# A change to a kernel

A Trainium2 kernel in raw Bass. Each change is traced through the code before it is run; then its result is given, and at the end why.

## The inputs

From the reference program:

~~~python
D_MODEL = 1024
BATCH = 1
SEQ = 1024
DEPTH = 1
DEC_BATCH = 8
DEC_SEQ = 1
PAST_LEN = 8192
PAGE_SIZE = 128
D_MLSTM = D_MODEL // 2
N_HEADS = 4
DK = D_MLSTM // N_HEADS
DV = DK
CHUNK = 128
D_CONV = D_MODEL - D_MLSTM
CONV_W = 31
D_IN = 4 * D_MLSTM + 2 * N_HEADS + 2 * D_CONV
N_GROUPS = 4
EXP_PER_GROUP = 8
N_EXPERTS = N_GROUPS * EXP_PER_GROUP
TOP_K = 2
D_EXPERT = 256
EPS = 1e-6
kernel_name = "hymba_mlstm_conformer_hiermoe_step"
_drawn_inputs = setup_inputs
def setup_inputs(seed: int = 0) -> dict:
    key = jax.random.key(seed)
    ks = jax.random.split(key, 32)
    f32 = jnp.float32
    def nrm(k, shape, scale):
        return jax.random.normal(k, shape, f32) * scale
    return {
        "x_prompt": nrm(ks[0], (BATCH, SEQ, D_MODEL), 1.0),
        "x_sample": nrm(ks[1], (DEC_BATCH, DEC_SEQ, D_MODEL), 1.0),
        "c_prompt": nrm(ks[2], (BATCH, D_MODEL), 1.0),
        "c_sample": nrm(ks[3], (DEC_BATCH, D_MODEL), 1.0),
        "state_mlstm_C": nrm(ks[4], (DEPTH, DEC_BATCH, N_HEADS, DK, DV), 0.1),
        "state_mlstm_n": nrm(ks[5], (DEPTH, DEC_BATCH, N_HEADS, DK), 0.1),
        "state_mlstm_m": nrm(ks[6], (DEPTH, DEC_BATCH, N_HEADS), 1.0),
        "cache_conv": nrm(ks[7], (DEPTH, DEC_BATCH, CONV_W - 1, D_CONV), 0.5),
        "w_ada": nrm(ks[8], (DEPTH, D_MODEL, 6 * D_MODEL), 0.5 * D_MODEL ** -0.5),
        "b_ada": nrm(ks[9], (DEPTH, 6 * D_MODEL), 0.02),
        "norm1_g": 1.0 + nrm(ks[10], (DEPTH, D_MODEL), 0.05),
        "w_in": nrm(ks[11], (DEPTH, D_MODEL, D_IN), D_MODEL ** -0.5),
        "b_igate": nrm(ks[12], (DEPTH, N_HEADS), 0.1),
        "b_fgate": 3.0 + nrm(ks[13], (DEPTH, N_HEADS), 0.5),
        "mh_norm_g": 1.0 + nrm(ks[14], (DEPTH, N_HEADS, DV), 0.05),
        "w_dw": nrm(ks[15], (DEPTH, CONV_W, 1, D_CONV), CONV_W ** -0.5),
        "b_dw": nrm(ks[16], (DEPTH, D_CONV), 0.02),
        "conv_ln_g": 1.0 + nrm(ks[17], (DEPTH, D_CONV), 0.05),
        "conv_ln_b": nrm(ks[18], (DEPTH, D_CONV), 0.02),
        "w_out": nrm(ks[19], (DEPTH, D_MODEL, D_MODEL), D_MODEL ** -0.5),
        "norm2_g": 1.0 + nrm(ks[20], (DEPTH, D_MODEL), 0.05),
        "w_grp_router": nrm(ks[21], (DEPTH, D_MODEL, N_GROUPS), D_MODEL ** -0.5),
        "b_grp_router": nrm(ks[22], (DEPTH, N_GROUPS), 0.01),
        "w_exp_router": nrm(ks[23], (DEPTH, D_MODEL, N_EXPERTS), D_MODEL ** -0.5),
        "b_exp_router": nrm(ks[24], (DEPTH, N_EXPERTS), 0.01),
        "w_gate": nrm(ks[25], (DEPTH, N_EXPERTS, D_MODEL, D_EXPERT), D_MODEL ** -0.5),
        "w_up": nrm(ks[26], (DEPTH, N_EXPERTS, D_MODEL, D_EXPERT), D_MODEL ** -0.5),
        "w_down": nrm(ks[27], (DEPTH, N_EXPERTS, D_EXPERT, D_MODEL), D_EXPERT ** -0.5),
        "final_g": 1.0 + nrm(ks[28], (D_MODEL,), 0.05),
    }
def setup_inputs(seed=0):
    import zlib
    import numpy as np
    out = dict(_drawn_inputs(seed))
    spreads = {}
    factors = {'mh_norm_g': 5.838,
     'b_dw': 6.632,
     'conv_ln_g': 6.049,
     'conv_ln_b': 8.0,
     'norm2_g': 3.067,
     'b_grp_router': 8.0,
     'b_exp_router': 8.0}
    for name, (base, spread) in spreads.items():
        noise = np.random.default_rng([zlib.crc32(name.encode()), seed]).standard_normal(out[name].shape)
        drawn = base * np.exp(spread * noise) if base else spread * noise
        out[name] = __import__('jax').numpy.asarray(drawn.astype(out[name].dtype))
    for name, factor in factors.items():
        out[name] = (out[name] * factor).astype(out[name].dtype)
    return out
~~~

## The kernel

This version passes the check below. Parts that the changes do not touch are left out, as marked.

~~~python
from contextlib import ExitStack
import concourse.bass as bass
from concourse import mybir
F32 = mybir.dt.float32
F32R = mybir.dt.float32r
BF16 = mybir.dt.bfloat16
I32 = mybir.dt.int32
ALU = mybir.AluOpType
ACT = mybir.ActivationFunctionType
AXX = mybir.AxisListType.X
P = 128
D = 1024
KD = D // P
T = 1024
NC_ = T // P
S = 8
NT = NC_ + 1
NTOK = T + S
TW = NTOK // 3
H = 4
DH = 128
CB = 4
CW = 31
PAD = CW - 1
ZW = PAD + T + S
SC = PAD + T
# ... lines 27 to 31 left out
U0, GB0, Q0, K0, V0, O0 = 0, 4, 8, 12, 16, 20
NZ = 24
# ... lines 34 to 40 left out
LNEXP = "natural_log_exp_and_others"
# ... lines 42 to 47 left out
AG = 2048
NAG = 6 * D // AG
MB = 6 * D // P
STEPS = {
    "PE": (
        "c9T_ps vT_ps gates_ps rowsT_ps cT_ps tails_ps cmean_ps mean_ps sumsq_ps n0T_ps vtok_ps "
# ... lines 54 to 63 stand in the diff
}
STEP = {name: (engine, n + 1) for engine, names in STEPS.items() for n, name in enumerate(names.split())}
class Chain:
    def __init__(self, eng, sem):
        self.eng, self.sem, self.n = eng, sem, 0
    def __call__(self, ins):
# ... lines 70 to 73 left out
    def last(self, ins):
        self.n += 1
        ins.then_inc(self.sem, 1)
        return ins
    def wait(self):
        self.eng.wait_ge(self.sem, self.n)
def build(nc, x_prompt, x_sample, c_prompt, c_sample, C0, n0, m0, cache, w_ada, b_ada, norm1_g, w_in,
# ... lines 81 to 90 left out
    with ExitStack() as ctx:
        sems = {}
        def sem(name):
            if name not in sems:
                sems[name] = ctx.enter_context(nc.semaphore(name))
            return sems[name]
        def step(name):
            return sem("steps_" + STEP[name][0])
        def after(name):
            return STEP[name][1]
# ... lines 101 to 103 left out
        def mark():
            marks_used[0] += 1
            return marks[0:1, marks_used[0] - 1:marks_used[0]]
        def sb(scope, name, shape, dt=F32):
            return scope.enter_context(nc.sbuf_tensor(name, shape, dt))
        def both(scope, raw, lo, shape):
            place = ExitStack()
            first = sb(place, raw, shape)
# ... lines 112 to 114 left out
        ps = ctx.enter_context(nc.psum_tensor("ps", [P, 8, 512], F32))
        marks = sb(ctx, "marks", [1, 64])
        ident = sb(ctx, "ident", [P, P])
        ones = sb(ctx, "ones", [P, P])
# ... lines 119 to 121 left out
        epst = sb(ctx, "epst", [P, 1])
# ... lines 123 to 150 left out
        csq = sb(st1, "csq", [P, CB, S])
# ... lines 152 to 191 left out
        bcv = sb(st1, "bcv", [P, 3, D])
        sm = sb(st1, "sm", [P, 12, S * H])
# ... lines 194 to 207 left out
        h2 = sb(st1, "h2", [P, D])
        h2T = sb(st1, "h2T", [P, KD, P])
        crstd = sb(st1, "crstd", [P, NTOK])
# ... lines 211 to 265 left out
        def store_tile(sp, t):
# ... lines 267 to 269 left out
            sp.dma_start(h2_dram[t * P:t * P + rows[t], :], h2[0:rows[t], :]).then_inc(sem("h2_out"), 16)
        def bc(ap, n):
            return ap.broadcast_to([P, H, n])
        def hb(ap):
            return ap.rearrange("p (h b) -> p h b", h=H)
        MEAN, YB, BB = 6, 6, (6, 0)
        cT = z[:, O0 + 2, 0:CB * S * CW].rearrange("p (k b w) -> p k b w", k=CB, b=S)
        cprod = z[:, O0 + 3, 0:CB * S * CW].rearrange("p (k b w) -> p k b w", k=CB, b=S)
# ... lines 278 to 283 stand in the diff
            return ident[0:n, h:h + 1].broadcast_to([n, P])
        def gate_rows(dve, chain):
            dve.wait_ge(sem("gates_ready"), 2)
            dve.wait_ge(step("softplus_ready"), after("softplus_ready"))
            chain(dve.scalar_tensor_tensor(out=gf[:, :], in0=gf[:, :], scalar=0.0, in1=gt[:, :], op0=ALU.min,
                                           op1=ALU.subtract))
            chain.last(dve.tensor_tensor_scan(mrow[:, 0:T], gf[:, 0:T], gi[:, 0:T], 0.0, ALU.add, ALU.max))
# ... lines 291 to 296 left out
            chain(dve.tensor_copy(mprev[:, 1:NC_], mrow[:, P - 1:T - 1:P]))
            chain(dve.tensor_tensor(negM[:, :], brow[:, 0:T], mrow[:, 0:T], ALU.subtract))
            chain.last(dve.tensor_tensor(rows_[0:H, :].rearrange("h (c t) -> h c t", c=NC_),
                                         negM[:, :].rearrange("h (c t) -> h c t", c=NC_),
                                         mprev[:, :].rearrange("h (c o) -> h c o", o=1).broadcast_to([H, NC_, P]), ALU.add))
            chain(dve.tensor_tensor(gt[:, 0:T], gi[:, 0:T], brow[:, 0:T], ALU.subtract))
            chain.last(dve.tensor_copy(rows_[32:32 + H, :], gt[:, 0:T]))
            chain.last(dve.tensor_copy(rows_[64:64 + H, :], mrow[:, 0:T]))
            dve.wait_ge(sem("late_in"), 64)
            chain(dve.tensor_tensor(srow[:, 1, :], gf[:, T:NTOK], m0t[:, :], ALU.add))
            chain(dve.tensor_tensor(mrow[:, T:NTOK], srow[:, 1, :], gi[:, T:NTOK], ALU.max))
            chain.last(dve.tensor_tensor(srow[:, 1, :], srow[:, 1, :], mrow[:, T:NTOK], ALU.subtract))
            chain.last(dve.tensor_tensor(srow[:, 0, :], gi[:, T:NTOK], mrow[:, T:NTOK], ALU.subtract))
            chain.last(dve.tensor_scalar(srow[:, 2, :], mrow[:, T:NTOK], -1.0, None, ALU.mult))
            chain.wait()
            dve.memset(mark(), 0.0).then_inc(step("rows_in"), 1)
        def act_rest(act, chain):
# ... lines 314 to 332 stand in the diff
                act.activation(out, ps[0:n, BB[k]:BB[k] + 2, :].rearrange("p b n -> p (b n)"), ACT.Copy)\
                   .then_inc(sem("bcv_ready"), 1)
            def c0_scale(c):
                for b in (2 * c - 2, 2 * c - 1):
                    for h in range(H):
                        act.activation(c0(b, h), c0(b, h), ACT.Copy, scale=sB[:, h, 1, b:b + 1])\
                           .then_inc(sem("c0_scaled"), 1)
            def tile_stats(i, n):
                act.wait_ge(sem("x2_ready"), i + 1)
                b = i % 2
                over = z[0:n, K0:O0, PAD + min(i, NC_ - 1) * P:PAD + (min(i, NC_ - 1) + 1) * P]
                chain(act.activation(over, x2[0:n, b, :].rearrange("p (k n) -> p k n", k=KD), ACT.Square,
                                     accum_out=ssq[0:n, b, 0:1]))
                chain(act.activation(ssq[0:n, b, 1:2], ssq[0:n, b, 0:1], ACT.Ln, bias=epst[0:n, :], scale=1.0 / D))
                act.activation(ssq[0:n, b, 1:2], ssq[0:n, b, 1:2], ACT.Exp, scale=-0.5).then_inc(sem("rstd_ready"), 1)
# ... lines 348 to 361 left out
            def values(c):
# ... lines 363 to 365 left out
                act.activation(vaug[:, :, 0:DH], ps[:, 3, :].rearrange("p (h d) -> p h d", h=H), ACT.Copy)\
                   .then_inc(sem("vaug_ready"), 1)
            def from_state(c):
                act.wait_ge(sem("n2_ps"), c + 1)
                if c:
                    act.wait_ge(sem("num_ready"), c)
                for h in range(H):
                    act.activation(n2s[:, h, :], ps[:, h // 2, (h % 2) * VA:(h % 2) * VA + VA], ACT.Copy,
                                   scale=rowsT[:, c, h:h + 1]).then_inc(sem("n2_ready"), 1)
            def head_rstd(c):
# ... lines 376 to 401 stand in the diff
                    chain(act.activation(sm[:, 8, :], ps[:, 5, 0:S * H], ACT.Ln, bias=epst[:, :], scale=1.0 / DH))
                    act.activation(sm[:, 8, :], sm[:, 8, :], ACT.Exp, scale=-0.5).then_inc(step("srstd_ready"), 1)
                if c <= 4:
                    c0_scale(c)
                from_state(c)
                tile_stats(c - 1, P)
            tile_h2T(NC_ - 3, P)
            broadcast(1, 0, bcs(0))
            head_rstd(NC_ - 1)
            broadcast(1, 1, bcs(1))
            broadcast(1, 2, bcs(2))
# ... lines 413 to 418 left out
        def rows_turned(dve, chain):
# ... lines 420 to 426 left out
            dve.memset(mark(), 0.0).then_inc(step("sB_ready"), 1)
        def centre(dve, a, b, src):
            zc = z[:, GB0:GB0 + CB, :]
# ... lines 430 to 432 left out
        def sample_conv(dve, chain):
# ... lines 434 to 440 left out
            dve.memset(mark(), 0.0).then_inc(step("cT_copied"), 1)
            for b in range(CB):
                chain.last(dve.tensor_tensor(cprod[:, b, :, :], cT[:, b, :, :],
                                             wdT[:, b:b + 1, :].broadcast_to([P, S, CW]), ALU.mult))
            chain.wait()
            chain(dve.tensor_reduce(zs, cprod[:, :, :, :], AXX, ALU.add))
            chain(dve.tensor_tensor(zs, zs, vT[:, VB:VB + CB].rearrange("p (b o) -> p b o", o=1).broadcast_to([P, CB, S]), ALU.add))
            dve.memset(mark(), 0.0).then_inc(step("conv_sum"), 1)
        def out_gate(dve, chain, h):
            dve.wait_ge(sem("z_evac"), 2 + O0 + h + 1)
            chain.last(dve.tensor_scalar(z[:, O0 + h, PAD:ZW], z[:, O0 + h, PAD:ZW], vT[:, VM + h:VM + h + 1], None, ALU.mult))
        def dve_rest(dve, chain):
            def signal(name):
                chain.wait()
                dve.memset(mark(), 0.0).then_inc(step(name) if name in STEP else sem(name), 1)
            zc = z[:, GB0:GB0 + CB, :]
            dve.wait_ge(step("mean_ps"), after("mean_ps"))
            for k in range(2):
# ... lines 459 to 465 stand in the diff
            signal("caug_ready")
            out_gate(dve, chain, 3)
            chain.last(dve.memset(oh[:, :, :, :], 0.0))
            chain.last(dve.memset(posc[:, :, :], 0.0))
            chain.last(dve.memset(mx[:, :, :], 0.0))
            chain.last(dve.memset(steps[:, 0:1], 0.0))
            chain.last(dve.memset(left[:, :], float(NOTOK)))
            q, k, v = (z[:, o:o + H, SC:ZW] for o in (Q0, K0, V0))
            w_, ai, em = (sB[:, :, f, :] for f in range(3))
            def sample_norm():
                dve.wait_ge(step("n0T_ps"), after("n0T_ps"))
                n0v = ps[:, 0, 0:S * H].rearrange("p (b h) -> p h b", h=H)
                chain.last(dve.tensor_tensor(hb(sm[:, 0, :]), q, k, ALU.mult))
                chain.last(dve.tensor_tensor(hb(sm[:, 1, :]), n0v, q, ALU.mult))
                chain.last(dve.tensor_copy(hb(sm[:, 2, :]), n0v))
                chain(dve.scalar_tensor_tensor(out=hb(sm[:, 9, :]), in0=k, scalar=QK, in1=w_, op0=ALU.mult, op1=ALU.mult))
                chain(dve.tensor_tensor(hb(sm[:, 10, :]), hb(sm[:, 2, :]), ai, ALU.mult))
                chain(dve.tensor_tensor(sm[:, 11, :].rearrange("p (b h) -> p h b", h=H), hb(sm[:, 10, :]),
                                        hb(sm[:, 9, :]), ALU.add))
                signal("snew_ready")
            def sample_heads():
                dve.wait_ge(step("qc_ps"), after("qc_ps"))
                dots = ps[:, 5, 64:128].rearrange("p (f h b) -> p f h b", f=2, h=H)
# ... lines 489 to 495 stand in the diff
                                               op0=ALU.mult, op1=ALU.max))
                chain(dve.tensor_tensor(hb(sm[:, 4, :]), hb(sm[:, 4, :]), em, ALU.max))
                chain.last(dve.reciprocal(sm[:, 5, :], sm[:, 4, :]))
                chain(dve.tensor_tensor(sm[:, 6, :], sm[:, 6, :], sm[:, 7, :], ALU.add))
                chain(dve.tensor_tensor(sm[:, 6, :], sm[:, 6, :], sm[:, 5, :], ALU.mult))
                signal("sh_ready")
            def sample_centre():
                dve.wait_ge(step("smean_ps"), after("smean_ps"))
                chain(dve.scalar_tensor_tensor(out=sm[:, 6, :], in0=ps[:, 5, 0:32], scalar=-1.0 / DH, in1=sm[:, 6, :],
                                               op0=ALU.mult, op1=ALU.add))
                chain(dve.tensor_tensor(sm[:, 7, :], sm[:, 6, :], sm[:, 6, :], ALU.mult))
                signal("ssq_ready")
            def sample_feats():
                dve.wait_ge(step("srstd_ready"), after("srstd_ready"))
                chain(dve.tensor_tensor(sm[:, 6, :], sm[:, 6, :], sm[:, 8, :], ALU.mult))
# ... lines 511 to 521 left out
            def tile_x2(i, n):
# ... lines 523 to 526 left out
                if i == 0:
                    dve.wait_ge(sem("bcv_ready"), 3)
                elif i == NC_:
                    dve.wait_ge(sem("bcv_ready"), 6)
# ... lines 531 to 543 left out
            def slot_read(k):
# ... lines 545 to 562 left out
                dve.memset(mark(), 0.0).then_inc(sem("slot_read"), 1)
# ... lines 564 to 593 left out
            def scores(c):
# ... lines 595 to 602 left out
                    dve.wait_ge(sem("kv_ps"), c)
                dve.scalar_tensor_tensor(out=kw[:, :, :], in0=ps[:, 2, :].rearrange("p (h t) -> p h t", h=H), scalar=QK,
                                         in1=bc(wx[:, :, P - 1:P], DH), op0=ALU.mult, op1=ALU.mult).then_inc(sem("kw_ready"), 1)
            def state(c):
                dve.wait_ge(sem("kv_ps"), c + 1)
                for h in range(H):
# ... lines 609 to 620 stand in the diff
                chain(dve.tensor_tensor(lst[:, 0, :], lst[:, 0, :], rowsT[:, c, 64:64 + H], ALU.max))
                chain(dve.reciprocal(lst[:, 1, :], lst[:, 0, :]))
                if c:
                    dve.wait_ge(sem("hT_ps"), c)
                chain(dve.tensor_tensor(hn[:, :, :], num[:, :, 0:DH],
                                        bc(lst[:, 1, :].rearrange("p (h o) -> p h o", o=1), DH), ALU.mult))
                for h in range(H):
                    chain.last(dve.bn_stats(bst[:, h, :], hn[:, h, :]))
                chain.wait()
                for h in range(H):
                    chain.last(dve.bn_aggr(bag[:, h, :], bst[:, h, :]))
                signal("var_ready")
                chain(dve.tensor_tensor(hn[:, :, :], hn[:, :, :], bc(bag[:, :, 0:1], DH), ALU.subtract))
            def head_scale(c):
                dve.wait_ge(sem("hrstd_ready"), c + 1)
                dve.tensor_tensor(hn[:, :, :], hn[:, :, :], bc(lst[:, 3, :].rearrange("p (h o) -> p h o", o=1), DH),
                                  ALU.mult).then_inc(sem("hn_ready"), 1)
            def feats(c):
                zo = z[:, O0:O0 + H, PAD + c * P:PAD + (c + 1) * P]
# ... lines 640 to 667 stand in the diff
                if c >= 3:
                    slot_read(c - 3)
                if c >= 2:
                    tile_h2(c - 2, P)
                if c >= 3:
# ... lines 673 to 678 stand in the diff
            head_scale(NC_ - 1)
            feats(NC_ - 1)
            slot_read(NC_ - 3)
            tile_h2(NC_ - 2, P)
            routed(NC_ - 3)
# ... lines 684 to 704 left out
        def channel_sums(pe, out, rhs):
            for b in range(CB):
                mm = pe.matmul(out, ones[:, :], rhs(b), start=(b == 0), stop=(b == CB - 1))
            return mm
        def conv_tails(pe):
            pe.wait_ge(step("cT_copied"), after("cT_copied"))
            for b in range(CB):
                mm = pe.transpose(ps[0:PAD + S, 7, b * P:(b + 1) * P], z[:, U0 + b, T:ZW], ident[:, :])
            mm.then_inc(step("tails_ps"), 1)
            pe.wait_ge(step("conv_sum"), after("conv_sum"))
            channel_sums(pe, ps[:, 6, 0:S], lambda b: z[:, GB0 + b, SC:ZW]).then_inc(step("cmean_ps"), 1)
        def conv_mean(pe):
            pe.wait_ge(step("csum_ready"), after("csum_ready"))
            pe.wait_ge(sem("tails_ready"), 1)
            for k in range(2):
                mm = pe.matmul(ps[:, MEAN + k, :], ones[:, :], z[:, U0, 512 * k:512 * (k + 1)], start=True, stop=True)
# ... lines 721 to 730 stand in the diff
                for q in range(KD):
                    if k == 0:
                        rows_in_ = src[:, at + q, 0:1].broadcast_to([P, P])
                        mm = pe.transpose(ps[:, BB[0] + q // 4, (q % 4) * P:(q % 4 + 1) * P], rows_in_, ident[:, :])
                    else:
                        mm = pe.transpose(ps[0:S, BB[1] + q // 4, (q % 4) * P:(q % 4 + 1) * P], src[:, at + q, 1:9], ident[:, :])
                mm.then_inc(sem("bcv_ps"), 1)
            def inputs(c):
                tok = slice(PAD + c * P, PAD + (c + 1) * P)
                pe.matmul(ps[:, 1, :], identb[:, :], causal[:, :].rearrange("p (o n) -> p o n", o=1).broadcast_to([P, H, P]),
                          start=True, stop=False, skip_group_check=True)
                for h in range(H):
                    mm = pe.matmul(ps[:, 1, h * P:(h + 1) * P], on_all(h, H), negM[:, c * P:(c + 1) * P], start=False,
                                   stop=(h == H - 1), skip_group_check=True)
# ... lines 745 to 750 left out
                if c == 0:
                    pe.wait_ge(sem("z_evac"), NZ + 2)
# ... lines 753 to 769 left out
            def state(c):
                pe.wait_ge(sem("vaug_ready"), c + 1)
                pe.wait_ge(sem("kw_ready"), c + 1)
                for h in range(H):
                    mm = pe.matmul(ps[:, 2 + h // 2, (h % 2) * VA:(h % 2) * VA + VA], kw[:, h, :], vaug[:, h, :],
                                   start=True, stop=True)
                mm.then_inc(sem("kv_ps"), 1)
            def numerator(c):
                for h in range(H):
                    mm = pe.matmul(ps[:, 4 + h // 2, (h % 2) * VA:(h % 2) * VA + VA], sT[:, h, :], vaug[:, h, :],
                                   start=True, stop=True)
                mm.then_inc(sem("num_ps"), 1)
            def heads_turned(c):
                pe.wait_ge(sem("hn_ready"), c + 1)
                for h in range(H):
                    mm = pe.transpose(ps[:, 4, h * P:(h + 1) * P], hn[:, h, :], ident[:, :])
                mm.then_inc(sem("hT_ps"), 1)
# ... lines 787 to 794 left out
            def out_conv(i):
                if i == 0:
                    pe.wait_ge(sem("wout_in"), 32)
                    pe.wait_ge(step("conv_done"), after("conv_done"))
                    pe.wait_ge(sem("bcv_ready"), 3)
# ... lines 800 to 840 left out
            def slot(k):
# ... lines 842 to 846 left out
                    mm = rank(k - 1, rows[k - 1])
                if k == NT:
                    mm = counts()
                if k >= 2:
                    mm = listed(k - 2, rows[k - 2])
# ... lines 852 to 896 stand in the diff
                    pe.transpose(ps[0:S * H, 5, 128:128 + DH], sm[:, 11, :], ident[:, :]).then_inc(step("nnew_ps"), 1)
                    pe.matmul(ps[:, 5, 0:32], ones[:, :], sm[:, 7, :], start=True, stop=True).then_inc(step("svar_ps"), 1)
# ... lines 899 to 904 stand in the diff
                    pe.wait_ge(step("ssq_ready"), after("ssq_ready"))
                elif c == 2:
                    pe.wait_ge(step("srstd_ready"), after("srstd_ready"))
                else:
                    pe.wait_ge(sem("slot_read"), c - 2)
                numerator(c)
# ... lines 911 to 920 left out
            pe.wait_ge(sem("bcv_ready"), 4)
# ... lines 922 to 925 left out
            pe.wait_ge(sem("bcv_ready"), 5)
# ... lines 927 to 929 left out
            pe.wait_ge(step("feats_ready"), after("feats_ready"))
            pe.wait_ge(sem("bcv_ready"), 6)
# ... lines 932 to 953 left out
        def moe_loads(sp):
# ... lines 955 to 961 left out
            sp.dma_start(fgb[:, :], final_g.rearrange("(o n) -> o n", o=1).broadcast_to([P, D])).then_inc(sem("fg_in"), 16)
# ... lines 963 to 1012 left out
        def moe_pool(pool, chain):
            pool.wait_ge(step("mlstm_done"), after("mlstm_done"))
            pool.memset(xg[:, :, :], 0.0).then_inc(sem("xg_zero"), 1)
            def gather(b, at):
                pool.indirect_dma_start(out=xg[:, b, :], out_offset=None, in_=h2_dram,
                                        in_offset=bass.IndirectOffsetOnAxis(ap=at, axis=0),
                                        bounds_check=NTOK - 1, oob_is_err=False).then_inc(sem(f"xg_in{b}"), 16)
# ... lines 1020 to 1023 left out
            def scatter(b, at):
                pool.indirect_dma_start(out=ye_dram, in_=ysb[:, b, :], in_offset=None,
                                        out_offset=bass.IndirectOffsetOnAxis(ap=at, axis=0),
                                        bounds_check=2 * NTOK - 1, oob_is_err=False).then_inc(sem(f"ye_out{b}"), 16)
# ... lines 1028 to 1041 left out
            def late_scatter(e, b, passes, free):
# ... lines 1043 to 1046 left out
                pool.tensor_tensor(passed[0:1, 1:2], ones[0:1, 0:1], ones[0:1, 0:1], ALU.add).then_inc(sem("scur_ready"), 1)
# ... lines 1048 to 1050 left out
            with pool.Fori(QUADS, QUADS + MORE) as r:
                with pool.If(nq + QUADS > r):
                    for q in range(NS):
# ... lines 1054 to 1057 left out
                        pool.tensor_tensor(passed[0:1, 0:1], ones[0:1, 0:1], ones[0:1, 0:1], ALU.add)                            .then_inc(sem("gcur_ready"), 1)
# ... lines 1059 to 1068 left out
        def moe_act(act, chain):
            def e_hi(e, s, turn, free):
                if free is not None:
                    act.wait_ge(sem("gu_ps"), free)
                for i in range(2):
                    act.wait_ge(sem(f"{'gu'[i]}_in{s}"), turn)
                    act.activation(ehi[:, s % 2, i, :, :], eraw[:, s, i, :, :], ACT.Copy).then_inc(sem("ehi_ready"), 1)
            def d_hi(e, s, turn, free):
# ... lines 1077 to 1079 left out
                act.activation(dhi[:, s % 2, :, :], draw[:, s, :, :], ACT.Copy).then_inc(sem("dhi_ready"), 1)
# ... lines 1081 to 1145 left out
            def weighted(i):
# ... lines 1147 to 1151 left out
                act.activation(ps[0:m, 2 * b:2 * b + 2, :].rearrange("p a n -> p (a n)"), y12[0:m, t, 0, :], ACT.Copy,
                               scale=wts[0:m, 0, t:t + 1]).then_inc(sem("ya_ready"), 1)
            def scaled(i):
# ... lines 1155 to 1157 left out
                act.activation(of[0:m, t, :], of[0:m, t, :], ACT.Copy, scale=ssq[0:m, b, 1:2]).then_inc(sem("of_ready"), 1)
            act.wait_ge(sem("g2b_ready"), 2)
            weighted(0)
            for i, t in enumerate(FINAL):
# ... lines 1162 to 1167 left out
                act.activation(ssq[0:m, b, 1:2], ssq[0:m, b, 1:2], ACT.Exp, scale=-0.5).then_inc(sem("rf_ready"), 1)
                if i:
                    scaled(i - 1)
        def moe_dve(dve, chain):
            def signal(name):
                chain.wait()
                dve.memset(mark(), 0.0).then_inc(step(name) if name in STEP else sem(name), 1)
# ... lines 1175 to 1275 left out
            dve.memset(mark(), 0.0).then_inc(step("experts_done"), 1)
# ... lines 1277 to 1359 left out
        def _(sp):
            def load(dst, src, s):
                sp.dma_start(dst, src).then_inc(sem(s), 16)
# ... lines 1363 to 1404 left out
            load(m_p.rearrange("(h o) -> h o", o=1), mrow[:, T - 1:T], "m_out")
            load(m_s.rearrange("b h -> h b"), mrow[:, T:NTOK], "m_out")
            with sp.Fori(CROUNDS + 2, SPLITS) as m:
                for u in range(2):
                    w_in_load(m, u, -512 * CROUNDS)
# ... lines 1410 to 1422 stand in the diff
            load(rbias[:, 0:NG], b_grp.rearrange("(o n) -> o n", o=1).broadcast_to([P, NG]), "wr_in")
            load(rbias[:, NG:NR], b_er.rearrange("(o n) -> o n", o=1).broadcast_to([P, NE]), "wr_in")
            for t in range(NT):
                b = t % 2
                if t == NC_ - 2:
                    sp.wait_ge(sem("cnew_ready"), S * H)
                    for i in range(4):
                        load(C_s[2 * i:2 * i + 2].rearrange("b h d e -> d (b h) e"),
                             z[:, U0 + i, 0:8 * DH].rearrange("p (x e) -> p x e", x=8), "c_out")
# ... lines 1432 to 1434 left out
                load(x2[0:rows[t], b, :], x_d[t], f"row_in{b}")
                if t >= 1:
                    store_tile(sp, t - 1)
                if t == 3:
                    sp.wait_ge(step("nnew_ready"), after("nnew_ready"))
                    load(n_s.rearrange("b h d -> (b h) d"), ntok[:, :], "out_done")
            store_tile(sp, NT - 1)
            sp.wait_ge(step("mlstm_done"), after("mlstm_done"))
# ... lines 1443 to 1446 left out
        def _(pool):
            chain = Chain(pool, sem("pool_chain"))
            pool.memset(ident[:, :], 0.0).then_inc(sem("pool_chain"), 1)
            pool.memset(identb[:, :], 0.0).then_inc(sem("pool_chain"), 1)
            pool.memset(causal[:, :], 0.0).then_inc(sem("pool_chain"), 1)
            pool.memset(ones[:, :], 1.0).then_inc(sem("pool_chain"), 1)
# ... lines 1453 to 1471 left out
            pool.memset(mark(), 0.0).then_inc(step("gate_zeroed"), 1)
# ... lines 1473 to 1479 left out
        def _(act):
            chain = Chain(act, sem("act_chain"))
            act.wait_ge(sem("c_in"), 32)
            act.activation(c9[:, :], c9[:, :], ACT.Silu).then_inc(step("csilu"), 1)
            act.wait_ge(step("dve_consts"), after("dve_consts"))
            act.preload_act_table_set(LNEXP)
            for t in range(NT):
# ... lines 1487 to 1492 left out
                act.activation(ssq[0:n, b, 1:2], ssq[0:n, b, 1:2], ACT.Exp, scale=-0.5).then_inc(sem("rstd_ready"), 1)
# ... lines 1494 to 1508 left out
            def evac(j):
                v = j % 2
                act.wait_ge(sem("z_done"), j + 3)
                act.activation(z[:, j, PAD:ZW].rearrange("p (c n) -> p c n", c=3), ps[:, 3 * v:3 * v + 3, 0:TW],
                               ACT.Sigmoid if GB0 <= j < Q0 or j >= O0 else ACT.Copy).then_inc(sem("z_evac"), 1)
# ... lines 1514 to 1518 left out
            for _ in range(2):
                act.activation(mark(), epst[0:1, 0:1], ACT.Copy).then_inc(sem("z_evac"), 1)
# ... lines 1521 to 1526 left out
            def h_hi(k):
                act.wait_ge(sem("hf_odd" if k % 2 else "hf_even"), k // 2 + 1)
                act.activation(hhi[:, k, :], hf[:, k, :], ACT.Copy).then_inc(sem("hhi_done"), 1)
# ... lines 1530 to 1546 left out
            act.activation(gi[:, :].rearrange("h (c n) -> h c n", c=3), ps[0:H, 0:3, 0:TW], ACT.Identity,
                           bias=bi[:, :]).then_inc(sem("gates_ready"), 1)
            chain(act.activation(gf[:, :].rearrange("h (c n) -> h c n", c=3), ps[32:32 + H, 0:3, 0:TW], ACT.Identity,
                                 bias=bf[:, :]))
            act.activation(mark(), epst[0:1, 0:1], ACT.Copy).then_inc(sem("gates_ready"), 1)
# ... lines 1552 to 1554 left out
            act.activation(gt[:, :], gt[:, :], ACT.Ln, bias=ones[0:H, 0:1]).then_inc(step("softplus_ready"), 1)
# ... lines 1556 to 1561 left out
            act.activation(mark(), epst[0:1, 0:1], ACT.Copy).then_inc(step("srow_ready"), 1)
# ... lines 1563 to 1567 left out
            act.activation(utail, ps[0:PAD + S, 7, :], ACT.Copy).then_inc(sem("tails_ready"), 1)
# ... lines 1569 to 1574 left out
            act.activation(csq[:, :, :], z[:, GB0:GB0 + CB, SC:ZW], ACT.Square).then_inc(sem("squares"), 1)
            for k in range(2):
                act.wait_ge(sem("centred"), k + 1)
                act.activation(z[:, U0:U0 + CB, 512 * k:512 * (k + 1)], z[:, GB0:GB0 + CB, PAD + 512 * k:PAD + 512 * (k + 1)],
                               ACT.Square).then_inc(sem("squares"), 1)
# ... lines 1580 to 1583 left out
        def _(dve):
            chain = Chain(dve, sem("dve_chain"))
            dve.memset(modr[:, :], 0.0).then_inc(step("modr_zero"), 1)
            dve.memset(epst[:, :], EPS).then_inc(step("dve_consts"), 1)
# ... lines 1588 to 1652 left out
            def glu(b):
                dve.wait_ge(sem("z_evac"), 2 + GB0 + b + 1)
                chain(dve.tensor_tensor(z[:, U0 + b, PAD:ZW], z[:, U0 + b, PAD:ZW], z[:, GB0 + b, PAD:ZW], ALU.mult))
            tapped = [0] * CB
            def taps(n, blocks):
                for _ in range(n):
# ... lines 1659 to 1663 left out
                    elif w < CW:
                        dve.wait_ge(sem(f"taps{b}"), w)
                        dve.scalar_tensor_tensor(
                            out=z[:, GB0 + b, PAD:SC], in0=z[:, U0 + b, w:w + T], scalar=wdT[:, b, w:w + 1],
                            in1=z[:, GB0 + b, PAD:SC], op0=ALU.mult, op1=ALU.add).then_inc(sem(f"taps{b}"), 1)
# ... lines 1669 to 1672 left out
            dve.wait_ge(sem("z_evac"), 2 + GB0 + 1)
# ... lines 1674 to 1685 left out
            for j in range(10, NZ):
# ... lines 1687 to 1701 left out
                if j == 22:
                    dve.wait_ge(step("cmean_ps"), after("cmean_ps"))
                    chain(centre(dve, SC, ZW, ps[:, 6, 0:S]))
                    dve.memset(mark(), 0.0).then_inc(step("centred_s"), 1)
# ... lines 1706 to 1714 left out
            dve.memset(mark(), 0.0).then_inc(step("csum_ready"), 1)
            dve_rest(dve, chain)
        @block.tensor
        def _(pe):
# ... lines 1719 to 1722 left out
            pe.wait_ge(step("csilu"), after("csilu"))
# ... lines 1724 to 1757 left out
            def products(whi_k, wlo_k, bank, n, lo_waits):
                for k in range(KD):
                    for i, (w, h) in enumerate(((whi_k, hhi), (wlo_k, hhi), (whi_k, hlo))):
                        first, last = k == 0 and i == 0, k == KD - 1 and i == 2
# ... lines 1762 to 1768 left out
            def project(j, u, v):
                pe.wait_ge(sem("whi_ready"), j + 1)
                pe.wait_ge(sem("wlo_ready"), j + 1)
                pe.wait_ge(sem("z_evac"), j + 1)
# ... lines 1773 to 1792 left out
            pe.wait_ge(sem("z_evac"), 4 * GROUND + 1)
# ... lines 1794 to 1796 left out
            pe.wait_ge(step("srow_ready"), after("srow_ready"))
# ... lines 1798 to 1847 left out
~~~

## The check

Each version is built for the chip and then run in the instruction-level simulator with its race detector on. The run must end, and the outputs must be finite and agree with the reference within bounds. A version can fail by a data race, a semaphore race, a deadlock, NaN or inf, wrong values, a read of memory that it has not written, or a refusal by the build. The simulator fills memory that was never written with NaN and refuses most reads of bytes that still belong to an earlier tile.

## Change 1, to the kernel above

~~~diff
--- before.py
+++ after.py
@@ -54,10 +54,10 @@
         "qc_ps smean_ps nnew_ps svar_ps"),
     "DVE": (
         "modr_zero dve_consts tables_ready c9T_ready A1_ready rows_in sB_ready cT_copied conv_sum centred_s csum_ready "
-        "conv_scaled snew_ready sh_ready ssq_ready feats_ready mlstm_done "
+        "snew_ready sh_ready ssq_ready feats_ready mlstm_done "
         "glists_ready oaddr_ready nov_ready gmax_ready ediff_ready experts_done last_ready"),
     "ACT": (
-        "csilu softplus_ready srow_ready crstd_ready conv_done vtok_ready nnew_ready srstd_ready "
+        "csilu softplus_ready srow_ready crstd_ready vtok_ready conv_done nnew_ready srstd_ready "
         "gexp_ready eexp_ready"),
     "POOL": (
         "none_ready iota_ready gate_zeroed"),
@@ -278,6 +278,9 @@
         utail = z[0:PAD + S, O0 + 1, 0:CB * P]
         def c0(b, h):
             return z[:, U0 + b // 2, ((b % 2) * H + h) * DH:((b % 2) * H + h + 1) * DH]
+        def query(h, b):
+            return h2[:, 0:H * S * S].rearrange("p (h b n) -> p h b n", h=H, b=S)[:, h, b, :]
+        QR = slice(2 * P, 3 * P)
         def bcs(i):
             return z[0:S, U0 + i, 0:D]
         def on_all(h, n):
@@ -314,19 +317,20 @@
             def signal(name):
                 chain.wait()
                 act.activation(mark(), epst[0:1, 0:1], ACT.Copy).then_inc(step(name) if name in STEP else sem(name), 1)
+            def conv_rstd_s():
+                act.wait_ge(sem("csq_ps"), 1)
+                chain(act.activation(crstd[:, T:NTOK], ps[:, 5, 0:S], ACT.Ln, bias=epst[:, :], scale=1.0 / (CB * P)))
+                act.activation(mark(), epst[0:1, 0:1], ACT.Copy).then_inc(sem("csq_read"), 1)
             def conv_rstd():
                 act.wait_ge(step("sumsq_ps"), after("sumsq_ps"))
-                chain.last(act.activation(crstd[:, T:NTOK], ps[:, 5, 0:S], ACT.Ln, bias=epst[:, :], scale=1.0 / (CB * P)))
                 chain(act.activation(crstd[:, 0:T], ps[:, MEAN:MEAN + 2, :].rearrange("p b n -> p (b n)"), ACT.Ln,
                                      bias=epst[:, :], scale=1.0 / (CB * P)))
                 act.activation(crstd[:, :], crstd[:, :], ACT.Exp, scale=-0.5).then_inc(step("crstd_ready"), 1)
-            def conv_swish():
-                act.wait_ge(step("conv_scaled"), after("conv_scaled"))
-                for b in range(CB):
+            def conv_swish(first, end):
+                for b in range(first, end):
+                    act.wait_ge(sem("conv_scaled"), b + 1)
                     chain.last(act.activation(z[:, GB0 + b, PAD:ZW], z[:, GB0 + b, PAD:ZW], ACT.Silu,
                                               scale=vT[:, VLG + b:VLG + b + 1], bias=vT[:, VLB + b:VLB + b + 1]))
-                signal("conv_done")
-                act.preload_act_table_set(LNEXP)
             def broadcast(k, i, out):
                 act.wait_ge(sem("bcv_ps"), 3 * k + i + 1)
                 n = (P, S)[k]
@@ -376,26 +380,28 @@
                 act.wait_ge(sem("var_ready"), c + 1)
                 chain(act.activation(lst[:, 2, :], bag[:, :, 1], ACT.Ln, bias=epst[:, :]))
                 act.activation(lst[:, 3, :], lst[:, 2, :], ACT.Exp, scale=-0.5).then_inc(sem("hrstd_ready"), 1)
+            broadcast(0, 0, bcv[:, 0, :])
+            conv_rstd_s()
             decay(0)
             values(0)
             conv_rstd()
             from_state(0)
-            broadcast(0, 0, bcv[:, 0, :])
-            conv_swish()
+            broadcast(0, 1, bcv[:, 1, :])
             act.wait_ge(step("vtok_ps"), after("vtok_ps"))
             act.activation(vtok[:, :], ps[0:S, 1, :], ACT.Copy).then_inc(step("vtok_ready"), 1)
-            head_rstd(0)
-            broadcast(0, 1, bcv[:, 1, :])
+            conv_swish(0, 1)
             broadcast(0, 2, bcv[:, 2, :])
+            conv_swish(1, CB)
+            signal("conv_done")
+            act.preload_act_table_set(LNEXP)
             for c in range(1, NC_):
                 decay(c)
                 if c >= 3:
                     tile_h2T(c - 3, P)
                 values(c)
-                if c >= 2:
-                    head_rstd(c - 1)
+                head_rstd(c - 1)
                 if c == 1:
-                    act.wait_ge(step("qc_ps"), after("qc_ps"))
+                    act.wait_ge(sem("qcr_ps"), 1)
                 if c == 2:
                     act.wait_ge(step("svar_ps"), after("svar_ps"))
                     act.activation(ntok[:, :], ps[0:S * H, 5, 128:128 + DH], ACT.Copy).then_inc(step("nnew_ready"), 1)
@@ -459,7 +465,15 @@
                 centre(dve, PAD + 512 * k, PAD + 512 * (k + 1), ps[:, MEAN + k, :]).then_inc(sem("centred"), 1)
             chain.last(dve.memset(logits[:, :, :], 0.0))
             out_gate(dve, chain, 2)
+            for k in range(2):
+                half = slice(512 * k, 512 * (k + 1))
+                dve.wait_ge(sem("squares"), k + 2)
+                chain(dve.tensor_tensor(z[:, U0:U0 + 2, half], z[:, U0:U0 + 2, half], z[:, U0 + 2:U0 + 4, half], ALU.add))
+                dve.tensor_tensor(z[:, U0, half], z[:, U0, half], z[:, U0 + 1, half], ALU.add).then_inc(sem("squares_summed"), 1)
             dve.wait_ge(sem("z_done"), NZ + 2)
+            chain(dve.memset(h2[:, 0:3 * P], 0.0))
+            dve.tensor_copy(h2[:, 0:H * S * S].rearrange("p (h x) -> p h x", h=H)[:, :, 0:S * S:S + 1],
+                            z[:, Q0:Q0 + H, SC:ZW]).then_inc(sem("query_ready"), 1)
             chain.last(dve.memset(caug[:, :, :], 0.0))
             chain.last(dve.memset(vaug[:, :, DH:DH + 1], 1.0))
             chain.last(dve.memset(vaug[:, :, DH + 1:VA], 0.0))
@@ -489,7 +503,8 @@
                 chain.last(dve.scalar_tensor_tensor(out=hb(sm[:, 3, :]), in0=dots[:, 0], scalar=QK, in1=w_,
                                                     op0=ALU.mult, op1=ALU.mult))
                 chain.last(dve.tensor_tensor(hb(sm[:, 4, :]), dots[:, 1], ai, ALU.mult))
-                chain(dve.tensor_tensor(hb(sm[:, 6, :]), ps[:, 5, 0:32].rearrange("p (h b) -> p h b", h=H), ai, ALU.mult))
+                chain(dve.tensor_tensor(hb(sm[:, 6, :]),
+                                        ps[:, 5, 3 * P:4 * P].rearrange("p (h x) -> p h x", h=H)[:, :, 0:S], ai, ALU.mult))
                 chain.last(dve.tensor_tensor(hb(sm[:, 7, :]), hb(sm[:, 3, :]), v, ALU.mult))
                 chain(dve.tensor_tensor(sm[:, 4, :], sm[:, 4, :], sm[:, 3, :], ALU.add))
                 chain(dve.scalar_tensor_tensor(out=sm[:, 4, :], in0=sm[:, 4, :], scalar=-1.0, in1=sm[:, 4, :],
@@ -609,12 +624,20 @@
                     dve.scalar_tensor_tensor(out=caug[:, h, :], in0=caug[:, h, :], scalar=dec[:, h, c:c + 1],
                                              in1=ps[:, 2 + h // 2, (h % 2) * VA:(h % 2) * VA + VA],
                                              op0=ALU.mult, op1=ALU.add).then_inc(sem("caug_ready"), 1)
-            def heads(c):
+            def query_rows():
+                dve.wait_ge(sem("qcr_ps"), 1)
+                for h in range(H):
+                    dve.tensor_copy(h2[32 * h:32 * h + S, QR], ps[32 * h:32 * h + S, 5, QR]).then_inc(sem("qcr_copied"), 1)
+            def conv_scale(first, end):
+                for b in range(first, end):
+                    dve.tensor_tensor(zc[:, b, PAD:ZW], zc[:, b, PAD:ZW], crstd[:, :], ALU.mult).then_inc(sem("conv_scaled"), 1)
+            def numerators(c):
                 dve.wait_ge(sem("num_ps"), c + 1)
                 dve.wait_ge(sem("n2_ready"), 4 * (c + 1))
                 dve.tensor_tensor(num[:, :, :].rearrange("p (a h) d -> p a h d", a=2),
                                   ps[:, 4:6, 0:2 * VA].rearrange("p a (h d) -> p a h d", h=2),
                                   n2s[:, :, :].rearrange("p (a h) d -> p a h d", a=2), ALU.add).then_inc(sem("num_ready"), 1)
+            def heads(c):
                 dve.wait_ge(sem("num_ready"), c + 1)
                 chain(dve.scalar_tensor_tensor(out=lst[:, 0, :], in0=num[:, :, DH], scalar=-1.0, in1=num[:, :, DH],
                                                op0=ALU.mult, op1=ALU.max))
@@ -640,28 +663,27 @@
                 dve.wait_ge(sem("hT_ps"), c + 1)
                 dve.tensor_tensor(zo, ps[:, 4, :].rearrange("p (h t) -> p h t", h=H), zo, ALU.mult).then_inc(sem("feat_ready"), 1)
             scores(0)
+            state(0)
+            numerators(0)
             dve.wait_ge(step("crstd_ready"), after("crstd_ready"))
-            chain(dve.tensor_tensor(zc[:, :, PAD:ZW], zc[:, :, PAD:ZW],
-                                    crstd[:, :].rearrange("p (o n) -> p o n", o=1).broadcast_to([P, CB, NTOK]), ALU.mult))
-            signal("conv_scaled")
-            state(0)
+            conv_scale(0, 1)
+            sample_norm()
+            conv_scale(1, CB)
+            query_rows()
             heads(0)
-            sample_norm()
-            head_scale(0)
-            feats(0)
-            sample_heads()
             for c in range(1, NC_):
                 if c >= 2:
                     state(c - 1)
                 if 2 <= c <= 5:
                     c0_update(c - 1)
                 if c >= 2:
+                    numerators(c - 1)
                     heads(c - 1)
                 scores(c)
-                if c >= 2:
-                    head_scale(c - 1)
-                    feats(c - 1)
+                head_scale(c - 1)
+                feats(c - 1)
                 if c == 1:
+                    sample_heads()
                     sample_centre()
                 if c == 2:
                     sample_feats()
@@ -673,6 +695,7 @@
                     routed(c - 3)
                 tile_x2(c - 1, P)
             state(NC_ - 1)
+            numerators(NC_ - 1)
             heads(NC_ - 1)
             dve.wait_ge(sem("caug_ready"), 1 + H * NC_)
             dve.memset(mark(), 0.0).then_inc(step("mlstm_done"), 1)
@@ -721,10 +744,10 @@
             mm.then_inc(step("mean_ps"), 1)
         def pe_rest(pe):
             def conv_squares():
-                pe.wait_ge(sem("squares"), 3)
-                channel_sums(pe, ps[:, 5, 0:S], lambda b: csq[:, b, :])
+                pe.wait_ge(sem("squares_summed"), 2)
+                pe.wait_ge(sem("bcv_ready"), 1)
                 for k in range(2):
-                    mm = channel_sums(pe, ps[:, MEAN + k, :], lambda b: z[:, U0 + b, 512 * k:512 * (k + 1)])
+                    mm = pe.matmul(ps[:, MEAN + k, :], ones[:, :], z[:, U0, 512 * k:512 * (k + 1)], start=True, stop=True)
                 mm.then_inc(step("sumsq_ps"), 1)
             def broadcast(k, i):
                 src, at = ((modT, 2 * KD), (A2, 0), (modT, 3 * KD))[i]
@@ -852,45 +875,48 @@
                 mm.then_inc(sem("lg_ps"), 1)
             def state_queries():
                 pe.wait_ge(sem("c0_in"), 64)
+                pe.wait_ge(sem("query_ready"), 1)
                 pe.wait_ge(sem("num_ready"), 1)
                 for b in range(S):
                     for h in range(H):
-                        pe.matmul(ps[:, 5, h * S + b:h * S + b + 1], c0(b, h), z[:, Q0 + h, SC + b:SC + b + 1],
-                                  start=True, stop=True)
-            pe.wait_ge(sem("z_evac"), NZ + 1)
+                        mm = pe.matmul(ps[32 * h:32 * h + S, 5, QR], query(h, b), c0(b, h),
+                                       start=(b == 0), stop=(b == S - 1), skip_group_check=True)
+                mm.then_inc(sem("qcr_ps"), 1)
+            pe.wait_ge(sem("centred"), 2)
+            broadcast(0, 0)
+            pe.wait_ge(sem("z_evac"), NZ + 2)
+            pe.wait_ge(sem("squares"), 1)
+            channel_sums(pe, ps[:, 5, 0:S], lambda b: csq[:, b, :]).then_inc(sem("csq_ps"), 1)
             inputs(0)
             conv_squares()
             from_state(0)
             state(0)
+            pe.wait_ge(sem("csq_read"), 1)
+            numerator(0)
             pe.wait_ge(step("crstd_ready"), after("crstd_ready"))
-            numerator(0)
-            broadcast(0, 0)
+            broadcast(0, 1)
             pe.wait_ge(sem("n2_ready"), 4)
             pe.wait_ge(sem("n0_in"), 16)
             pe.transpose(ps[:, 0, 0:S * H], ntok[:, :], ident[0:S * H, 0:S * H]).then_inc(step("n0T_ps"), 1)
             for h in range(H):
                 mm = pe.transpose(ps[0:S, 1, h * DH:(h + 1) * DH], z[:, V0 + h, SC:ZW], ident[:, :])
             mm.then_inc(step("vtok_ps"), 1)
-            pe.wait_ge(sem("bcv_ready"), 1)
-            broadcast(0, 1)
-            state_queries()
-            heads_turned(0)
-            pe.wait_ge(step("snew_ready"), after("snew_ready"))
-            pe.matmul(ps[:, 5, 64:128], ones[:, :], sm[:, 0:2, :].rearrange("p f n -> p (f n)"), start=True, stop=True)\
-              .then_inc(step("qc_ps"), 1)
             pe.wait_ge(sem("bcv_ready"), 2)
             broadcast(0, 2)
+            state_queries()
             for c in range(1, NC_):
                 pe.wait_ge(sem("n2_ready"), 4 * c)
                 if c == 1:
                     pe.wait_ge(step("vtok_ready"), after("vtok_ready"))
+                    pe.wait_ge(step("snew_ready"), after("snew_ready"))
                 inputs(c)
                 out_conv(c - 1)
-                if c >= 2:
-                    heads_turned(c - 1)
+                heads_turned(c - 1)
                 if c == 1:
-                    pe.wait_ge(step("sh_ready"), after("sh_ready"))
-                    pe.matmul(ps[:, 5, 0:32], ones[:, :], sm[:, 6, :], start=True, stop=True).then_inc(step("smean_ps"), 1)
+                    pe.wait_ge(sem("qcr_copied"), H)
+                    pe.transpose(ps[:, 5, 3 * P:4 * P], h2[:, QR], ident[:, :])
+                    pe.matmul(ps[:, 5, 64:128], ones[:, :], sm[:, 0:2, :].rearrange("p f n -> p (f n)"), start=True, stop=True)\
+                      .then_inc(step("qc_ps"), 1)
                 if c == 2:
                     pe.wait_ge(sem("num_ready"), 2)
                     pe.wait_ge(step("ssq_ready"), after("ssq_ready"))
@@ -899,6 +925,9 @@
                 if c >= 3:
                     slot(c - 3)
                 out_heads(c - 1)
+                if c == 1:
+                    pe.wait_ge(step("sh_ready"), after("sh_ready"))
+                    pe.matmul(ps[:, 5, 0:32], ones[:, :], sm[:, 6, :], start=True, stop=True).then_inc(step("smean_ps"), 1)
                 from_state(c)
                 state(c)
                 if c == 1:
@@ -1410,13 +1439,17 @@
             sp.wait_ge(sem("tails_ready"), 1)
             load(conv_p, utail[0:PAD, :], "tails_out")
             load(conv_s[:, PAD - 1, :], utail[PAD:PAD + S, :], "tails_out")
+            def state_load(i):
+                load(z[:, U0 + i, 0:8 * DH].rearrange("p (x e) -> p x e", x=8),
+                     C0[2 * i:2 * i + 2].rearrange("b h d e -> d (b h) e"), "c0_in")
+            sp.wait_ge(sem("squares_summed"), 2)
+            for i in range(1, 4):
+                state_load(i)
             sp.wait_ge(sem("z_done"), NZ + 2)
             load(ntok[:, :], n0.rearrange("b h d -> (b h) d"), "n0_in")
             load(wout[:, H:KD, :], w_out[H * P:D, :].rearrange("(k p) n -> p k n", p=P), "wout_in")
             sp.wait_ge(step("sumsq_ps"), after("sumsq_ps"))
-            for i in range(4):
-                load(z[:, U0 + i, 0:8 * DH].rearrange("p (x e) -> p x e", x=8),
-                     C0[2 * i:2 * i + 2].rearrange("b h d e -> d (b h) e"), "c0_in")
+            state_load(0)
             load(wout[:, 0:H, :], w_out[0:H * P, :].rearrange("(k p) n -> p k n", p=P), "wout_in")
             load(wr[:, :, 0:NG], w_grp.rearrange("(p k) n -> p k n", p=P), "wr_in")
             load(wr[:, :, NG:NR], w_er.rearrange("(p k) n -> p k n", p=P), "wr_in")
~~~

### Trace

1. The hunks, in order.
 - STEPS: `conv_scaled` leaves the DVE list; `vtok_ready` moves before `conv_done` on ACT.
 - New views: `query(h, b)` in h2 columns 0:256, and `QR` = 256:384.
 - ACT: `conv_rstd_s` (bank 5, crstd T:NTOK, sems `csq_ps` and `csq_read`), split `conv_swish`, reordered opening, `head_rstd(0)` moved into c=1, wait on `qcr_ps`.
 - DVE prologue: sum of squares over U0..U0+3 (`squares_summed`); h2 memset and query diagonal (`query_ready`).
 - `sample_heads`: reads bank 5 columns 384:512.
 - DVE: `query_rows`, `conv_scale`, `numerators` split from `heads`, new order.
 - PE: one matmul per half in `conv_squares`, new `state_queries`, new order, a transpose, a later `smean_ps`.
 - SP: C0 loads 1..3 earlier, load 0 after `sumsq_ps`.

2. Does the step order match the counters? ACT issues `crstd_ready` in `conv_rstd`, then `vtok_ready`, then `signal("conv_done")`, then at c=2 `nnew_ready` and `srstd_ready`. That is the new list. DVE drops `conv_scaled` and signals `snew_ready`, `sh_ready`, `ssq_ready`, `feats_ready` in that order. PE issues sumsq, n0T, vtok, qc, smean, then nnew and svar at c=2. All match. `mark()` gains one in `conv_rstd_s` and loses the DVE `signal("conv_scaled")`, so 64 marks suffice as before.

3. Sum of squares. `wait_ge(sem("squares"), k + 2)`: csq gives 1 and the halves give 2 and 3, so each half is present. The first add makes U0+=U0+2 and U1+=U0+3, chained, and the second makes U0+=U1. One ones-matmul of U0 equals the old four-matmul sum. `squares_summed` reaches 2 only after both halves, and PE waits for 2. This closes with the right values.

4. May C0 overwrite U0+1..U0+3 that early? SP waits for `squares_summed` 2; the last readers of columns 0:1024 there are those adds, after the taps on the same data. The PE tail transposes read columns T:ZW, from 1024 up, and the load ends at 1024. U0 waits for `sumsq_ps`. Four loads of 16 give 64, and the only printed wait is for 64.

5. Banks 6 and 7. `broadcast(0, 0)` writes them after `centred` 2, so DVE has read both means; `conv_mean` had waited for `tails_ready`, so the bank 7 tails were read. `conv_squares` waits for `bcv_ready` 1. `broadcast(0, 1)` follows `crstd_ready`, which follows ACT's read of MEAN. `broadcast(0, 2)` waits for `bcv_ready` 2, and `out_conv(0)` waits for 3. Each handover is covered.

6. Bank 5 before the numerator. Evacuation of j=23 (banks 3..5) ends before `z_evac` NZ+2 = 26, which PE waits for. The csq sums go to columns 0:8, ACT reads them under a chained wait and then increments `csq_read`; PE waits for it before `numerator(0)`. crstd's later whole-row Exp follows the chained Ln.

7. Query values. The view (h, b, n) has index 64h + 8b + n; the copy fills 0:64:9 per head, eight slots where n=b. So `query(h, b)` has column b = q and zeros elsewhere, from the memset that is chained before the copy. The matmul gives row b of an [8, 128] block, `query.T @ C`. For h=0..3 the outputs start at partitions 0, 32, 64, 96, all legal column tiles. z's Q blocks 8..11 were evacuated: `out_gate` 2 made DVE wait for `z_evac` 25.

8. Accumulation. b is the outer loop; does a `start` at b=0 on head 1 erase head 0? The Trainium skill's PSUM page says that a first matmul clears the bits of its bank only over the quadrants written. Heads sit in separate quadrants, so all four groups remain open through b=7. No other bank 5 write stands between. Numerator(0)'s columns may reach past 256, but `num_ready` 1 shows that they were read. Eight rows, each receiving its own product plus zeros, are correct.

9. Turning the rows. DVE copies [32h:32h+8] of bank 5 into h2 QR, input and output in the same quadrant, after `qcr_ps`. PE waits for `qcr_copied` 4, then transposes all 128 rows; the others hold the memset's zeros, so no NaN. Column 384+32h+b is read by `(h x)` with x=32 and 0:S. The dots matmul to 64:128 carries `qc_ps`, and since matmuls complete in order it covers the transpose. The dots need sm 0 and 1, covered by the `snew_ready` wait before `inputs(1)`.

10. Reuse of h2 and bank 5. `tile_h2(0)` runs at c=2 on DVE, after `sample_heads` waited for `qc_ps`; PE's reads of h2 are over. The smean matmul waits for `sh_ready`, so DVE's read of bank 5 is complete. `numerator(1)` waits for `ssq_ready`. ACT's `c0_scale(1)` overwrites C0 only after `qcr_ps` 1, when the queries have read it.

11. Banks 0 and 1: `n0T_ps` and `vtok_ps` follow `n2_ready` 4. `inputs(1)` waits for both `vtok_ready` and `snew_ready`, the latter after DVE copied n0v. Closed.

12. Can the new order deadlock at the start? PE: centred, broadcast 0, csq, inputs(0), conv_squares. ACT: broadcast 0, csq Ln, decay(0), values(0), conv_rstd, from_state(0). DVE supplies `squares_summed` before it waits on anything of scores(0), and it sets caug before scores. PE `state(0)` needs kw (DVE scores(0)) and vaug (ACT), both reachable. Numerator(0) needs `csq_read`, which ACT gives before decay(0). DVE state(0), numerators(0), then `crstd_ready`, which needs no further DVE work.

13. Trip c=1. ACT finishes Silu from `conv_scaled` 1..4, signals `conv_done`, and goes to decay(1). DVE: query_rows, heads(0), scores(1), head_scale(0), feats(0), sample_heads. PE: inputs(1), out_conv(0), heads_turned(0), then qc, out_heads(0), smean, state(1). ACT's head_rstd(0) needs `var_ready` 1, issued before scores(1). Nothing waits backwards. At c=4 and c=7 the pattern is the old one; after the last trip DVE calls numerators(7) before heads(7).

14. `conv_scale` reads zc that `centre` wrote on the same engine. `crstd_ready` follows PE's wait for `centred` 2, so an order exists. Each ACT Silu waits for b+1.

15. Unseen: the scopes under h2 and bcv, now written earlier. The h2 memset stands after `z_done` NZ+2, and bcv is written after PE passed every projection, which favours safety. The declaration lines are left out.

16. Forecast: no fault is found in the printed lines. The riskiest new access is the quadrant-packed accumulation in bank 5 with its turn through h2; `qcr_copied` at H and the `qc_ps` wait before `tile_h2` close it. What remains is buffer aliasing in omitted lines.

Verdict before the run: it passes the check (chance of passing: 84 in 100).

### Result

The version passed the check. It also gave the right result on a Trainium2 chip.

## Why change 1 passed

A near version failed with a data race:

~~~text
PsumBankConflict: PSUM bank conflict (core 0): PE WRITE(ps) and the earlier Activation READ(ps) both use PSUM bank 5, partitions 0-31, and nothing orders them: the earlier instruction is Activation instruction #125 and engine PE is only synchronized with Activation instructions through #124.
Prior Instruction I-1449 : ACT Activation wait:S[steps_PE]>=9 out=[dt.float32@crstd_set+1024:[[1032, 128], [1, 8]]] in=[dt.float32@ps_set+3040:[[4096, 128], [1, 8]], dt.float32@epst_set:[[1, 128], [1, 1]], 0.001953125, 0] func=ActivationFunctionType.Ln  update:S[act_chain]++1
[cut]
~~~

From that version to this one (the hunks that bear on the fault; 4 others are left out):

~~~diff
--- before.py
+++ after.py
@@ -282,5 +282,4 @@
             return h2[:, 0:H * S * S].rearrange("p (h b n) -> p h b n", h=H, b=S)[:, h, b, :]
         QR = slice(2 * P, 3 * P)
-        CS = slice(480, 480 + S)
         def bcs(i):
             return z[0:S, U0 + i, 0:D]
@@ -319,7 +318,10 @@
                 chain.wait()
                 act.activation(mark(), epst[0:1, 0:1], ACT.Copy).then_inc(step(name) if name in STEP else sem(name), 1)
+            def conv_rstd_s():
+                act.wait_ge(sem("csq_ps"), 1)
+                chain(act.activation(crstd[:, T:NTOK], ps[:, 5, 0:S], ACT.Ln, bias=epst[:, :], scale=1.0 / (CB * P)))
+                act.activation(mark(), epst[0:1, 0:1], ACT.Copy).then_inc(sem("csq_read"), 1)
             def conv_rstd():
                 act.wait_ge(step("sumsq_ps"), after("sumsq_ps"))
-                chain.last(act.activation(crstd[:, T:NTOK], ps[:, 5, CS], ACT.Ln, bias=epst[:, :], scale=1.0 / (CB * P)))
                 chain(act.activation(crstd[:, 0:T], ps[:, MEAN:MEAN + 2, :].rearrange("p b n -> p (b n)"), ACT.Ln,
                                      bias=epst[:, :], scale=1.0 / (CB * P)))
@@ -380,4 +382,5 @@
                 act.activation(lst[:, 3, :], lst[:, 2, :], ACT.Exp, scale=-0.5).then_inc(sem("hrstd_ready"), 1)
             broadcast(0, 0, bcv[:, 0, :])
+            conv_rstd_s()
             decay(0)
             values(0)
@@ -743,6 +745,4 @@
         def pe_rest(pe):
             def conv_squares():
-                pe.wait_ge(sem("squares"), 1)
-                channel_sums(pe, ps[:, 5, CS], lambda b: csq[:, b, :])
                 pe.wait_ge(sem("squares_summed"), 2)
                 pe.wait_ge(sem("bcv_ready"), 1)
@@ -885,9 +885,12 @@
             pe.wait_ge(sem("centred"), 2)
             broadcast(0, 0)
-            pe.wait_ge(sem("z_evac"), NZ + 1)
+            pe.wait_ge(sem("z_evac"), NZ + 2)
+            pe.wait_ge(sem("squares"), 1)
+            channel_sums(pe, ps[:, 5, 0:S], lambda b: csq[:, b, :]).then_inc(sem("csq_ps"), 1)
             inputs(0)
             conv_squares()
             from_state(0)
             state(0)
+            pe.wait_ge(sem("csq_read"), 1)
             numerator(0)
             pe.wait_ge(step("crstd_ready"), after("crstd_ready"))
~~~

The easiest place to break is bank 5 when `numerator(0)` writes it. PE now issues `numerator(0)` before `pe.wait_ge(step("crstd_ready"), after("crstd_ready"))`. In the old kernel that wait stood ahead of it and covered ACT's read of the sample sums in `ps[:, 5, 0:S]`.

The near version had the early numerator without a replacement wait. Its message names ACT instruction #125, the `Ln` whose input offset is 3040 = 5*512 + 480, that is `ps[:, 5, CS]`. PE knew ACT only through #124, likely the `vaug_ready` activation of `values(0)`. The message does not name the PE write; it is likely `numerator(0)`. Moving the sums to columns 480:488 did not help. The message and the Trainium skill's PSUM page agree that a conflict goes by bank and quadrant, not by address. The near version on a chip is not run.

Here PE puts the sums in `ps[:, 5, 0:S]` with `csq_ps`. ACT reads them in `conv_rstd_s`, then raises `csq_read`, and `pe.wait_ge(sem("csq_read"), 1)` stands before `numerator(0)`. ACT does this before `decay(0)`, needing only work PE has already issued, so no cycle arises.

The four open query groups also hold: each has its own 32-partition quadrant, and `start=(b == 0)` clears only that quadrant's bits, as the same page states.

The trace in hindsight. The forecast was right. Step 6 decided it: it followed the sample sums through `csq_ps`, ACT's `Ln` and `csq_read` to `numerator(0)`, the handover that the near version lacked. Step 8 rightly used the quadrant rule for the packed groups. The recounts hold: `z_evac` 26 for j=23, diagonal 0:64:9, four C0 loads giving 64, `QR` 256:384. Step 15 left the scopes of h2 and bcv open, and step 6's "chained wait" rests on the `Chain` call lines, which are left out; the simulator and chip runs found no fault in either. Step 16 ranked the packed queries as riskiest, while the near run shows the bank 5 handover had actually failed.

To carry over. When a PE write is moved ahead of a wait that used to precede it, list every ACT or DVE access to the same PSUM bank and quadrants that the wait covered, and for each that no remaining wait covers, use another bank or quadrant or find a new wait. Choosing other columns of the bank does not replace one.
